# A change to a kernel

A Trainium2 kernel in raw Bass. Each change is traced through the code before it is run; then its result is given, and at the end why.

## The inputs

From the reference program:

~~~python
D_MODEL = 1024
BATCH = 1
SEQ = 256
DEPTH = 2
D_MIX = D_MODEL
N_DIRS = 2
DN_HEADS = 4
DN_DK = 128
DN_DV = 128
DN_KEY = DN_HEADS * DN_DK
DN_VAL = DN_HEADS * DN_DV
DN_CONV = 5
DN_CHUNK = 64
HY_WIDTH = D_MIX - DN_VAL
HY_ORDER = 2
HY_SHORT = 3
HY_EMB = 33
HY_FILTER_HIDDEN = 64
HY_DIRS = 2
HY_FAST_DECAY_PCT = 0.3
HY_SLOW_DECAY_PCT = 1.5
HY_DECAY_TARGET = 1e-2
D_FF = 2816
RMS_EPS = 1e-6
_O_Q = DN_KEY
_O_K = 2 * DN_KEY
_O_V = _O_K + DN_VAL
_O_Z = _O_V + DN_VAL
_O_B = _O_Z + N_DIRS * DN_HEADS
_O_A = _O_B + N_DIRS * DN_HEADS
D_IN = _O_A + 3 * HY_WIDTH
IN_SPLITS = (_O_Q, _O_K, _O_V, _O_Z, _O_B, _O_A)
DA_HEADS = 4
DA_QK_DIM = 64
DA_V_DIM = 2 * DA_QK_DIM
RET_HEADS = 4
RET_QK_DIM = 64
RET_V_DIM = 64
RET_CHUNK = 128
SC_WIDTH = 256
SC_GROUPS = 4
CONV_W = 3
REL_BUCKETS = 32
REL_MAX_DIST = 128
ROPE_THETA = 10000.0
Q_BLOCK = 128
EPS = 1e-6
N_BRANCH = 3
DA_QK_W = DA_HEADS * 2 * DA_QK_DIM
DA_V_W = DA_HEADS * DA_V_DIM
RET_QK_W = RET_HEADS * RET_QK_DIM
def setup_inputs(seed=0):
    out = dict(first_inputs(seed))
    for name, value in second_inputs(seed + 1).items():
        if name != "x":
            out[name + "_2"] = value
    return out
def setup_inputs(seed=0):
    import zlib
    import numpy as np
    out = dict(_drawn_inputs(seed))
    spreads = {}
    factors = {'dn_norm': 3.93,
     'hy_f_freq': 8.0,
     'hy_norm': 2.749,
     'ffn2_norm': 4.392,
     'b_gate_2': 8.0,
     'da_q_norm_g_2': 4.211,
     'da_k_norm_g_2': 4.69,
     'da_subln_g_2': 4.041,
     'ret_norm_g_2': 5.753,
     'sc_conv_b_2': 6.973,
     'ffn_conv_b_2': 7.08}
    for name, (base, spread) in spreads.items():
        noise = np.random.default_rng([zlib.crc32(name.encode()), seed]).standard_normal(out[name].shape)
        drawn = base * np.exp(spread * noise) if base else spread * noise
        out[name] = __import__('jax').numpy.asarray(drawn.astype(out[name].dtype))
    for name, factor in factors.items():
        out[name] = (out[name] * factor).astype(out[name].dtype)
    return out
~~~

## The kernel

This version passes the check below. Parts that the changes do not touch are left out, as marked.

~~~python
import math
from contextlib import ExitStack
import numpy as np
import concourse.bass as bass
import concourse.mybir as mybir
F32 = mybir.dt.float32
F32R = mybir.dt.float32r
I32 = mybir.dt.int32
F16 = mybir.dt.float16
ALU = mybir.AluOpType
ACT = mybir.ActivationFunctionType
AX_X = mybir.AxisListType.X
P = 128
D = 1024
L = 256
RB = L // P
KC = D // P
# ... lines 18 to 23 left out
HYW, EMB, HID = 512, 33, 64
# ... lines 25 to 30 left out
BUCKETS, MAX_DIST = 32, 128
# ... lines 32 to 44 left out
def constants():
# ... lines 46 to 103 left out
    half = BUCKETS // 2
# ... lines 105 to 113 left out
    def __init__(self, sem, per, start=0):
        self.sem, self.per, self.start = sem, per, start
    def due(self, l, k):
        return l * self.per + (self.start + k)
class Chain:
    def __init__(self, sem, start, per):
        self.sem, self.start, self.per, self.n = sem, start, per, 0
    def step(self, l):
        self.n += 1
        return l * self.per + (self.start + self.n)
def emit(nc, ins, out, count):
    steps = {}
    with ExitStack() as ctx:
# ... lines 127 to 141 left out
        earlier = masks[:, 0:2 * P].rearrange("p (d n) -> p d n", d=DIRS)
# ... lines 143 to 160 left out
        gain_cols = sb("gain_cols", [P, 10, KC])
        root_tok, root_old = stat[:, 32:34], stat[:, 34:36]
        ss_gained, ss_eps, ss_all = stat[:, 36:38], stat[:, 38:40], stat[:, 40:42]
        gain_now = sb("gain_now", [P, 2, KC])
# ... lines 165 to 198 left out
        skip = at("skip", 83, [P, 2, HYW])
# ... lines 200 to 224 left out
        w_ba = at("w_ba", 58, [P, KC, 16])
        wba_hi = at("wba_hi", 62, [P, KC, 16], F32R)
        wba_lo = at("wba_lo", 62.5, [P, KC, 16], F32R)
        brow = at("brow", 79, [4, HK])
        onehot = at("onehot", 80.5, [BUCKETS, HK])
        gates = at("gates", 0, [P, 24, L])
# ... lines 231 to 251 left out
        yT_hi = at("yT_hi", 60, [P, KC, L], F32R)
        yT_lo = at("yT_lo", 68, [P, KC, L], F32R)
        yacc = at("yacc", 84, [P, KC, L])
        psA = psum("psA", [P, 4, 512])
        psB = psum("psB", [P, 4, 512])
# ... lines 257 to 308 left out
            row_mm=4, row_arg=4, row_exp=4, q_exp=2, q_dec=2, kk_mm=1, attn=4, mt=5,
            masked=24, p_mm=28, q_new=24, t_new=4, u_new=4, tu_mm=20, tu_copy=24,
            v1_mm=2, v1=2, k_dec=2, s_mm=2, s_copy=2, ks_mm=2, rest=2, v2_mm=2, v2=2, o_mm=2,
            o_sq=2, o_ss=2, o_root=2, o_z=2, o_y=2))
        s2 = one_stack(dict(
            cols2_tp=1, cols2=1, lam_sum=1, lam_exp=1, ev_act=8, ev_dve=40, rg_sig=1, gate_sig=24,
# ... lines 315 to 321 stand in the diff
            return (Chain(h, 0, n1), Chain(h, DEPTH * n1 + mid, n2), Chain(h, DEPTH * n1, 0))
        act_chain, dve_chain = chain("act_chain"), chain("dve_chain")
        def raw_half(s, kind):
            u = raw[:, (s // 2) % RAW, :]
            if kind == "A":
                return u.rearrange("p (c n) -> p c n", c=KC)[:, :, (s % 2) * P:(s % 2 + 1) * P]
            return u[:, (s % 2) * HALF:(s % 2 + 1) * HALF]
        def split_half(t, s, kind):
            v = t[:, s % SLOTS, :]
            return v.rearrange("p (c n) -> p c n", c=KC) if kind == "A" else v
        def product(o, a_hi, a_lo, b_hi, b_lo, start, stop, skip=False):
            nc.tensor.matmul(o, a_lo, b_hi, start=start, stop=False, skip_group_check=skip)
            nc.tensor.matmul(o, a_hi, b_lo, start=False, stop=False, skip_group_check=skip)
            return nc.tensor.matmul(o, a_hi, b_hi, start=False, stop=stop, skip_group_check=skip)
# ... lines 336 to 341 stand in the diff
        def evicted(i):
            return by_dve.index(i) + 2
        scratch = nc.dram_tensor("bias_rows", (4, HK), F32, kind="Internal").ap()
        block = ctx.enter_context(nc.Block())
        @block.sync
        def _(sp):
# ... lines 348 to 370 left out
            def layer_params1(l, part):
# ... lines 372 to 377 left out
                elif part == 1:
                    for n, name in enumerate(("hy_f_b1", "hy_f_b2", "hy_f_b3", "hy_f_freq")):
# ... lines 380 to 388 left out
                else:
# ... lines 390 to 393 left out
                    param(skip[:, :, :], ins["hy_skip"][bass.ds(l, 1)].rearrange("o a c -> (o a) c").partition_broadcast(P))
            def layer_params2(l):
                for n, name in enumerate(("da_q_norm_g_2", "da_k_norm_g_2", "ret_norm_g_2")):
# ... lines 397 to 415 left out
            for l in range(DEPTH):
# ... lines 417 to 421 left out
                for i, c0 in enumerate(order):
                    if c0 == 0:
                        by_block = ins["w_in"].rearrange("l (c p) n -> (l c) p n", p=P)
                        unit(l, 0, 33 + i, by_block[bass.ds(l * KC, KC), :, 0:2 * P].rearrange("c p n -> p c n"))
# ... lines 426 to 428 left out
                for i, u in enumerate((2, 3, 0, 1)):
# ... lines 430 to 452 left out
        def _(act):
            A = nc.scalar.activation
            def round_half(st, l, n):
# ... lines 456 to 462 left out
                A(split_half(w_hi, n, kinds[n]), raw_half(n, kinds[n]), ACT.Copy).then_inc(hi_done[st].sem, 1)
# ... lines 464 to 470 left out
            def norm_out_gained(st, l, q, x0):
                square_rows(st, l, x0, 0)
                act.wait_ge(gain_chosen[st].sem, gain_chosen[st].due(l, q // 2))
                for i in range(4):
                    act.wait_ge(n_tp[st].sem, n_tp[st].due(l, 4 * q + i + 1))
                    for kc in (2 * i, 2 * i + 1):
                        ins_ = A(xT_hi[:, kc, :], psA[:, i, (kc % 2) * L:(kc % 2 + 1) * L], ACT.Copy,
# ... lines 478 to 480 left out
            def turned_out(l, x0):
                square_rows(1, l, x0, 0)
                act.wait_ge(gain_kept, 2)
                for i in range(4):
                    act.wait_ge(n_tp[1].sem, n_tp[1].due(l, i + 1))
                    for kc in (2 * i, 2 * i + 1):
                        ins_ = A(xT_hi[:, kc, :], psA[:, i, (kc % 2) * L:(kc % 2 + 1) * L], ACT.Copy,
# ... lines 488 to 535 left out
            def norm_out(st, l, q):
                for i in range(4):
                    act.wait_ge(n_tp[st].sem, n_tp[st].due(l, 4 * q + i + 1))
                    A(xT_hi[:, 2 * i:2 * i + 2, :], psA[:, i, :].rearrange("p (c n) -> p c n", c=2),
                      ACT.Copy).then_inc(n_hi[st].sem, 1)
            def ffn(st, l, f, s0):
                for j in range(NF // 2):
# ... lines 543 to 561 left out
                    for i in range(2):
# ... lines 563 to 566 left out
                        A(hT_hi[:, n, :], hfull[:, i, :], ACT.Copy).then_inc(f_hi[st].sem, 1)
                    if st == 0 and f == 0 and j in (6, 8, 10):
                        mlp_sin(l, j // 2 - 3)
                    if st == 0 and f == 1 and l == DEPTH - 1 and j == 6:
                        for h in range(4):
                            act.wait_ge(bias_turned, h + 1)
                            A(hankel[:, h, :], psB[:, 2 + h // 2, (h % 2) * L:(h % 2 + 1) * L], ACT.Copy).then_inc(bias_flat, 1)
# ... lines 574 to 578 left out
            def stack1_mixer(l):
                ch = act_chain[0]
                g = lambda a, b: small[:, a:b]
                for k in range(10):
                    act.wait_ge(s1["spec_mm"].sem, s1["spec_mm"].due(l, k + 1))
                    A(spec[:, k // 5, k % 5, :], psA[:, k % 4, :], ACT.Copy).then_inc(s1["spec"].sem, 1)
                norm_out(0, l, 1)
                for i in range(28):
                    round_half(0, l, 66 + i + AHEAD)
                    if i < 24:
# ... lines 589 to 592 left out
                        else:
                            b = i - 12
                            A(qkvT[:, b, :], psA[:, i % 3, 0:L], ACT.Copy, scale=cols[:, 24 + b:25 + b]).then_inc(s1["conv_mid"].sem, 1)
                    for k in {6: (0, 1), 10: (2, 3), 14: (4,), 15: (5,)}.get(i, ()):
                        act.wait_ge(s1["hy_turned"].sem, s1["hy_turned"].due(l, k + 1))
                        ps = psB[:, k, :] if k < 4 else psA[:, 3, :]
                        A(hynat[:, k % 2, k // 2, :], ps, ACT.Copy).then_inc(s1["hy_nat"].sem, 1)
                    if i >= 24:
                        act.wait_ge(half_used[0].sem, half_used[0].due(l, 66 + i + 1))
                        A(zT[:, i - 24, :], psA[:, i % 3, 0:L], ACT.Copy).then_inc(s1["z_out"].sem, 1)
# ... lines 603 to 633 left out
                for b in range(4):
                    if b % 2 == 0:
                        act.wait_ge(s1["hy_back"].sem, s1["hy_back"].due(l, b // 2 + 1))
                    A(xT_hi[:, 4 + b, :], psA[:, 1 + b // 2 * 2, (b % 2) * L:(b % 2 + 1) * L], ACT.Copy,
                      scale=cols[:, 109 + b:110 + b]).then_inc(s1["y_hi"].sem, 1)
                for k in range(4):
                    act.wait_ge(s1["kv_turned"].sem, s1["kv_turned"].due(l, k + 1))
                    dst = (knat, vnat)[k // 2]
                    A(dst[:, k % 2, :, :], psB[:, k, :].rearrange("p (h n) -> p h n", h=4), ACT.Copy).then_inc(s1["kv_nat"].sem, 1)
# ... lines 643 to 652 left out
                for b in range(1, LEVELS):
                    for k in range(4):
                        act.wait_ge(s1["tu_mm"].sem, s1["tu_mm"].due(l, 4 * (b - 1) + k + 1))
                        A(TU[:, k].rearrange("p a h n -> p (a h) n"), psA[:, k, :].rearrange("p (h n) -> p h n", n=BL), ACT.Copy)\
# ... lines 657 to 661 left out
                for k in (0, 3, 1, 2):
                    A(U[0:BL, k, :, 0:BL], U64[0:BL, k], ACT.Copy)
                    A(U[BL:P, k, :, BL:P], U64[BL:P, k], ACT.Copy).then_inc(s1["tu_copy"].sem, 1)
                for d in range(DIRS):
                    act.wait_ge(s1["s_mm"].sem, s1["s_mm"].due(l, d + 1))
                    A(Sst[:, d, :, :], psA[:, 2 + d, :].rearrange("p (h n) -> p h n", h=4), ACT.Copy).then_inc(s1["s_copy"].sem, 1)
# ... lines 668 to 679 left out
                for p in range(2):
                    act.wait_ge(s1["o_y"].sem, s1["o_y"].due(l, p + 1))
                    A(xT_hi[:, 2 * p:2 * p + 2, :], oy[:, 2 * p:2 * p + 2, :], ACT.Copy).then_inc(s1["y_hi"].sem, 1)
                for k in range(4, 8):
                    round_half(0, l, 94 + k + AHEAD)
            def exp_scores(l, k):
                act.wait_ge(s2["sc_max"].sem, s2["sc_max"].due(l, k + 1))
                ps = psB[:, (k + 2) % 4, :]
                for q, (a, z) in enumerate(((0, L), (L, 3 * P))):
                    n = 2 * k + q
                    ins_ = A(prob[:, k, a:z], ps[:, a:z], ACT.Exp, bias=small[:, 320 + n:321 + n], accum_out=small[:, 336 + n:337 + n])
                ins_.then_inc(s2["sc_exp"].sem, 1)
            def stack2_mixer(l):
                ch = act_chain[1]
                def gate(n):
                    act.wait_ge(s2["ev_dve"].sem, s2["ev_dve"].due(l, evicted(26 + n)))
                    A(gates[:, n, :], gates[:, n, :], ACT.Sigmoid, bias=cols[:, 12 + n:13 + n]).then_inc(s2["gate_sig"].sem, 1)
                for i in range(50):
                    round_half(1, l, i + AHEAD)
                    if i < 8:
                        act.wait_ge(half_used[1].sem, half_used[1].due(l, i + 1))
                        A(qkT[:, i, :], psA[:, i % 2, 0:L], ACT.Copy).then_inc(s2["ev_act"].sem, 1)
                    if i < 6:
                        mixer_root(l, i)
                    if i == 8:
                        act.wait_ge(s2["ev_dve"].sem, s2["ev_dve"].due(l, 1))
# ... lines 706 to 717 left out
                    if 33 <= i < 37:
                        h = i - 33
                        act.wait_ge(s2["a_turned"].sem, s2["a_turned"].due(l, h + 1))
                        A(aT[:, h, :], psB[:, (h + 2) % 4, 0:3 * P], ACT.Copy).then_inc(s2["a_copy"].sem, 1)
# ... lines 722 to 735 left out
                    if i == 42:
                        act.wait_ge(s2["ev_dve"].sem, s2["ev_dve"].due(l, evicted(19)))
# ... lines 738 to 741 left out
                    if i == 46:
                        act.wait_ge(s2["oa_y"].sem, s2["oa_y"].due(l, 1))
                        A(daT_hi[:, :, :], rr2[:, 0:4, :], ACT.Copy).then_inc(s2["o_hi"].sem, 1)
                act.wait_ge(half_used[1].sem, half_used[1].due(l, 50))
                act.wait_ge(s2["or_y"].sem, s2["or_y"].due(l, 1))
                A(xT_hi[:, 4:6, :], rr2[:, 4:6, :], ACT.Copy).then_inc(s2["o_hi"].sem, 1)
                A(xT_hi[:, 6:8, :], sco[:, :, :], ACT.Copy).then_inc(s2["o_hi"].sem, 1)
                for n in (22, 23):
# ... lines 750 to 758 stand in the diff
            for l in range(DEPTH):
                act_chain[0].n = 0
                for n in range(AHEAD):
                    round_half(0, l, n)
                norm_out_gained(0, l, 0, -4)
                ffn(0, l, 0, 0)
# ... lines 765 to 779 left out
        def _(pool):
# ... lines 781 to 800 left out
            for st, kinds in ((0, KIND1), (1, KIND2)):
                for l in range(DEPTH):
                    for n, kind in enumerate(kinds):
                        pool.wait_ge(hi_done[st].sem, hi_done[st].due(l, n + 1))
                        nc.gpsimd.tensor_tensor(split_half(w_lo, n, kind), raw_half(n, kind),
                                                split_half(w_hi, n, kind).bitcast(F32), ALU.subtract)\
# ... lines 807 to 810 left out
        def _(dve):
            V = nc.vector
            def inverse_root(l, ch, dst, total, scale):
                as_int = dst.bitcast(I32)
                V.tensor_scalar(nv, total, scale, EPS, ALU.mult, ALU.add).then_inc(ch.sem, 1)
# ... lines 816 to 818 left out
                V.tensor_scalar(as_int, as_int, -1, 0x5F3759DF, ALU.mult, ALU.add)
                V.tensor_scalar(nv, nv, -0.5, None, ALU.mult).then_inc(ch.sem, 1)
                dve.wait_ge(ch.sem, ch.step(l))
                for k in range(3):
# ... lines 823 to 826 left out
                    V.scalar_tensor_tensor(dst, ny, 1.5, dst, ALU.add, ALU.mult).then_inc(ch.sem, 1)
                    dve.wait_ge(ch.sem, ch.step(l))
            def norm_scale(st, l, q):
# ... lines 830 to 832 left out
                for c in range(2):
                    v = slice(c * 512, (c + 1) * 512)
# ... lines 835 to 837 left out
            def norm_rest(st, l, q):
                for i in range(4):
                    dve.wait_ge(n_hi[st].sem, n_hi[st].due(l, 4 * q + i + 1))
                    v = xT_hi[:, 2 * i:2 * i + 2, :].bitcast(F32)
                    V.tensor_tensor(xT_lo[:, 2 * i:2 * i + 2, :], psA[:, i, :].rearrange("p (c n) -> p c n", c=2), v,
                                    ALU.subtract).then_inc(n_lo[st].sem, 1)
            def norm_gained(st, l, q):
                for i in range(4):
                    dve.wait_ge(n_hi[st].sem, n_hi[st].due(l, 4 * q + i + 1))
                    for kc in (2 * i, 2 * i + 1):
                        ins_ = V.scalar_tensor_tensor(xT_lo[:, kc, :], psA[:, i, (kc % 2) * L:(kc % 2 + 1) * L],
                                                      gain_now[:, q // 2, kc:kc + 1], xT_hi[:, kc, :].bitcast(F32),
                                                      ALU.mult, ALU.subtract)
                    ins_.then_inc(n_lo[st].sem, 1)
            def mixer_gained(l):
                for i in range(4):
                    dve.wait_ge(n_hi[1].sem, n_hi[1].due(l, i + 1))
                    for kc in (2 * i, 2 * i + 1):
                        ins_ = V.scalar_tensor_tensor(xT_lo[:, kc, :], psA[:, i, (kc % 2) * L:(kc % 2 + 1) * L],
                                                      gain_cols[:, 7 + l, kc:kc + 1], xT_hi[:, kc, :].bitcast(F32),
                                                      ALU.mult, ALU.subtract)
# ... lines 859 to 873 left out
            def add_to_x(st, l, q, s, scale):
                for rb in range(RB):
                    for c in range(2):
# ... lines 877 to 882 left out
                        V.scalar_tensor_tensor(v, psB[:, 2 * rb + c, :], by, v, ALU.mult, ALU.add)\
                            .then_inc(x_ready[st].sem, 1)
            def ffn(st, l, f, s0):
                ch = dve_chain[st]
                def convolve(n, i):
                    dve.wait_ge(half_used[st].sem, half_used[st].due(l, s0 + 4 * (n // 2) + i + 1))
                    ps, o = psA[:, i, 0:L], gconv[:, i, :]
# ... lines 890 to 892 left out
                    V.tensor_tensor(ps, ps, root_row[:, :], ALU.mult).then_inc(ch.sem, 1)
                    dve.wait_ge(ch.sem, ch.step(l))
                    V.tensor_scalar(o, ps, c(2), cols[:, 102 + n:103 + n], ALU.mult, ALU.add).then_inc(ch.sem, 1)
                    dve.wait_ge(ch.sem, ch.step(l))
                    V.scalar_tensor_tensor(o[:, 1:L], ps[:, 0:L - 1], c(1), o[:, 1:L], ALU.mult, ALU.add).then_inc(ch.sem, 1)
                    dve.wait_ge(ch.sem, ch.step(l))
                    V.scalar_tensor_tensor(o[:, 2:L], ps[:, 0:L - 2], c(0), o[:, 2:L], ALU.mult, ALU.add)\
# ... lines 900 to 942 left out
            def split_gate_weights(l):
# ... lines 944 to 946 left out
                V.tensor_tensor(wba_lo[:, :, :], w_ba[:, :, :], wba_hi[:, :, :].bitcast(F32), ALU.subtract).then_inc(s1["wba"].sem, 1)
# ... lines 948 to 951 left out
            def mlp_argument(l, k):
# ... lines 953 to 959 left out
                V.tensor_scalar(a, psB[0:HID, 3, 0:L], cols[0:HID, 113 + k:114 + k],
                                                cols[0:HID, 116:117], ALU.add, ALU.mult).then_inc(ch.sem, 1)
                dve.wait_ge(ch.sem, ch.step(l))
                V.tensor_scalar(n, a, 1 / (2 * math.pi), big, ALU.mult, ALU.add).then_inc(ch.sem, 1)
                dve.wait_ge(ch.sem, ch.step(l))
                V.tensor_scalar(n, n, big, None, ALU.subtract).then_inc(ch.sem, 1)
                dve.wait_ge(ch.sem, ch.step(l))
                for c in (c1, c2, c3):
                    V.scalar_tensor_tensor(a, n, -c, a, ALU.mult, ALU.add).then_inc(ch.sem, 1)
# ... lines 969 to 971 left out
            def filters(l):
                for k in range(4):
                    o, rb = k // 2, k % 2
                    ps = (psA, psB)[o]
# ... lines 976 to 979 left out
                    V.tensor_tensor(b, ps[:, 2 * rb + 1, :], decay[:, rb, 1, :], ALU.mult).then_inc(s1["filt"].sem, 1)
                    dve.wait_ge(s1["filt"].sem, s1["filt"].due(l, 2 * k + 2))
                    V.tensor_tensor(even[:, rb, o, :], f, b, ALU.add).then_inc(s1["even"].sem, 1)
                    dve.wait_ge(s1["even"].sem, s1["even"].due(l, k + 1))
                    V.tensor_tensor(b, f, b, ALU.subtract).then_inc(s1["odd"].sem, 1)
            def convolve1(l, i):
                ch = dve_chain[0]
                dve.wait_ge(s1["conv_mid"].sem, s1["conv_mid"].due(l, i + 1))
                ps = psA[:, i % 3, 0:L]
# ... lines 989 to 1003 left out
            def spectral_product(l, o, b):
# ... lines 1005 to 1018 left out
                V.tensor_tensor(Ysp[:, 2 + b, :], Ysp[:, 2 + b, :], ytmp[:, 1, :], ALU.add).then_inc(s1["y_spec"].sem, 1)
            def hyena_gate(l, o, rb):
# ... lines 1021 to 1025 left out
                V.tensor_tensor(ytmp[:, rb, :], src, skip[:, o, :], ALU.mult).then_inc(ch.sem, 1)
                dve.wait_ge(ch.sem, ch.step(l))
                dve.wait_ge(s1["inv_mm"].sem, s1["inv_mm"].due(l, 2 * o + rb + 1))
                V.tensor_tensor(ytmp[:, rb, :], ytmp[:, rb, :], psB[:, rb, :], ALU.add).then_inc(ch.sem, 1)
                dve.wait_ge(ch.sem, ch.step(l))
                V.tensor_tensor(zz[:, rb, :], ytmp[:, rb, :], hynat[:, rb, 1 + o, :], ALU.mult).then_inc(s1["zz"].sem, 1)
            def stack1_projections(l):
                ch = dve_chain[0]
                for i in range(24):
# ... lines 1035 to 1051 left out
                    if i == 20:
                        for rb in range(RB):
                            alpha = small[:, 312 + 16 * rb:320 + 16 * rb]
                            V.tensor_tensor(small[:, 16 + 8 * rb:24 + 8 * rb], alpha, small[:, 8:16], ALU.add).then_inc(ch.sem, 1)
# ... lines 1056 to 1058 left out
            def deltanet(l):
# ... lines 1060 to 1065 left out
                V.tensor_scalar(g(64, 80), g(48, 64), 1.0, None, ALU.add).then_inc(s1["g_sum"].sem, 1)
                dve.wait_ge(s1["g_sum"].sem, s1["g_sum"].due(l, 1))
                V.tensor_scalar(g(96, 112), g(64, 80), 1.0, None, ALU.subtract).then_inc(ch.sem, 1)
                dve.wait_ge(ch.sem, ch.step(l))
                V.tensor_tensor(g(96, 112), g(48, 64), g(96, 112), ALU.subtract).then_inc(ch.sem, 1)
# ... lines 1071 to 1076 left out
                V.tensor_tensor(g(128, 144), g(128, 144), g(80, 96), ALU.add).then_inc(ch.sem, 1)
                dve.wait_ge(ch.sem, ch.step(l))
                V.scalar_tensor_tensor(g(128, 144), g(16, 32), 0.0, g(128, 144), ALU.max, ALU.add).then_inc(ch.sem, 1)
# ... lines 1080 to 1087 left out
                for b in range(4):
                    dve.wait_ge(s1["y_hi"].sem, s1["y_hi"].due(l, b // 2 * 2 + 2))
                    V.scalar_tensor_tensor(xT_lo[:, 4 + b, :], psA[:, 1 + b // 2 * 2, (b % 2) * L:(b % 2 + 1) * L],
                                           cols[:, 109 + b:110 + b], xT_hi[:, 4 + b, :].bitcast(F32),
                                           ALU.mult, ALU.subtract).then_inc(s1["y_lo"].sem, 1)
                dve.wait_ge(s1["g_cum"].sem, s1["g_cum"].due(l, 1))
                V.tensor_tensor(g(336, 352), psB[:, 0, 0:16], g(352, 368), ALU.add)
                V.tensor_copy(g(200, 216), psB[:, 0, 0:16]).then_inc(ch.sem, 1)
                dve.wait_ge(ch.sem, ch.step(l))
                V.tensor_tensor(g(216, 232), psB[:, 0, 16:32], g(200, 216), ALU.subtract).then_inc(s1["g_decays"].sem, 1)
                dve.wait_ge(tables_loaded, 32)
                for k in range(4):
                    d, c = k // 2, k % 2
                    dve.wait_ge(s1["row_mm"].sem, s1["row_mm"].due(l, k + 1))
                    for h in range(4):
                        n = 336 + 8 * c + 4 * d + h
                        ins_ = V.scalar_tensor_tensor(DT[:, k, h, :], psA[:, k, h * P:(h + 1) * P], g(n, n + 1), earlier[:, d, :],
                                                      ALU.subtract, ALU.min)
# ... lines 1106 to 1114 left out
                four = lambda ps: ps.rearrange("p (h n) -> p h n", h=4)
                diag64 = ident64[:, :].unsqueeze(1).to_broadcast([P, 4, BL])
                dve.wait_ge(s1["kk_mm"].sem, s1["kk_mm"].due(l, 1))
                for k in range(4):
                    dve.wait_ge(s1["row_exp"].sem, s1["row_exp"].due(l, k + 1))
                    for r in (slice(0, BL), slice(BL, P)):
                        ins_ = V.tensor_tensor(MT[r, k, :, :], four(psB[r, k % 2, :])[:, :, r], DT[r, k, :, r], ALU.mult)
                    ins_.then_inc(s1["mt"].sem, 1)
                for k in range(4):
                    d = k // 2
                    r, n = slice(BL * d, BL * d + BL), slice(BL * (1 - d), BL * (2 - d))
                    ins_ = V.tensor_tensor(across[r, k, :, :], four(psB[r, k % 2, :])[:, :, n], DT[r, k, :, n], ALU.mult)
                ins_.then_inc(s1["mt"].sem, 1)
                for k in range(4):
                    dve.wait_ge(s1["masked"].sem, s1["masked"].due(l, k + 1))
                    V.tensor_tensor(U64[:, k], diag64, Mm[0][:, k, :, :], ALU.subtract).then_inc(s1["u_new"].sem, 1)
                    dve.wait_ge(s1["p_mm"].sem, s1["p_mm"].due(l, k + 1))
                    V.tensor_tensor(T[:, k], diag64, four(psA[:, k, 0:L]), ALU.subtract).then_inc(s1["t_new"].sem, 1)
                    V.tensor_tensor(attnT[:, k, :, :], four(psB[:, 2 + k % 2, :]), DT[:, k, :, :], ALU.mult).then_inc(s1["attn"].sem, 1)
                for b in range(1, LEVELS):
                    for k in range(4):
                        dve.wait_ge(s1["p_mm"].sem, s1["p_mm"].due(l, 4 * b + k + 1))
                        V.tensor_tensor(Q[:, k, :, :], diag64, four(psB[:, k, 0:L]), ALU.subtract).then_inc(s1["q_new"].sem, 1)
# ... lines 1138 to 1140 left out
                for c in range(RB):
                    dve.wait_ge(s1["p_mm"].sem, s1["p_mm"].due(l, 26 + c + 1))
                    for d in range(DIRS):
                        r, n = slice(BL * d, BL * d + BL), slice(BL * (1 - d), BL * (2 - d))
# ... lines 1145 to 1155 left out
                for d in range(DIRS):
                    dve.wait_ge(s1["ks_mm"].sem, s1["ks_mm"].due(l, d + 1))
                    for h in range(4):
                        n = 264 + idx(d, 1 - d, h)
                        ins_ = V.scalar_tensor_tensor(Rr[:, d, h, :], psA[:, d, h * P:(h + 1) * P], g(n, n + 1),
                                                      vnat[:, 1 - d, h, :], ALU.mult, ALU.add)
# ... lines 1162 to 1166 left out
                for p in range(2):
                    v = slice(2 * p, 2 * p + 2)
# ... lines 1169 to 1171 left out
                for p in range(2):
                    v = slice(2 * p, 2 * p + 2)
# ... lines 1174 to 1176 left out
                for p in range(2):
                    v = slice(2 * p, 2 * p + 2)
                    dve.wait_ge(s1["y_hi"].sem, s1["y_hi"].due(l, 5 + p))
                    V.tensor_tensor(xT_lo[:, v, :], oy[:, v, :], xT_hi[:, v, :].bitcast(F32), ALU.subtract).then_inc(s1["y_lo"].sem, 1)
            def rotate(l):
# ... lines 1182 to 1184 left out
                for k in range(2):
                    two = lambda n: rotary[:, n, :].unsqueeze(1).to_broadcast([P, 2, L])
                    v = slice(2 * k, 2 * k + 2)
# ... lines 1188 to 1190 left out
                    ins_ = V.tensor_tensor(rqkr[:, v, :], rqkr[:, v, :], rtmp[:, :, :], ALU.add)
# ... lines 1192 to 1195 left out
            def short_convolution(l):
                ch = dve_chain[1]
                dve.wait_ge(s2["ev_dve"].sem, s2["ev_dve"].due(l, evicted(25)))
                for b in range(2):
                    w = lambda k: cols[:, 4 + 2 * k + b:5 + 2 * k + b]
                    o, v = sco[:, b, :], scx[:, b, :]
                    V.tensor_scalar(o, v, w(2), cols[:, 10 + b:11 + b], ALU.mult, ALU.add).then_inc(ch.sem, 1)
                    dve.wait_ge(ch.sem, ch.step(l))
                    V.scalar_tensor_tensor(o[:, 1:L], v[:, 0:L - 1], w(1), o[:, 1:L], ALU.mult, ALU.add).then_inc(ch.sem, 1)
                    dve.wait_ge(ch.sem, ch.step(l))
                    V.scalar_tensor_tensor(o[:, 2:L], v[:, 0:L - 2], w(0), o[:, 2:L], ALU.mult, ALU.add).then_inc(ch.sem, 1)
                    dve.wait_ge(ch.sem, ch.step(l))
                    V.tensor_tensor(o, o, scb[:, b, :], ALU.mult)
            def row_maxima(l, k):
                ch = dve_chain[1]
                ps, m = psB[:, (k + 2) % 4, :], small[:, 304 + 2 * k:306 + 2 * k]
# ... lines 1212 to 1214 left out
                V.tensor_tensor_reduce(ps[:, 0:L], ps[:, 0:L], hankel[:, h, :], 1.0, -1e30, ALU.add, ALU.max, m[:, 0:1])
                V.tensor_tensor_reduce(ps[:, L:3 * P], ps[:, L:3 * P], hankel[:, h, P:L], 1.0, -1e30, ALU.add, ALU.max, m[:, 1:2])\
# ... lines 1217 to 1219 left out
            def weigh_maps(l, h):
# ... lines 1221 to 1227 left out
                for q, (a, z) in enumerate(((0, L), (L, 3 * P))):
                    p0, p1 = prob[:, 2 * h, a:z], prob[:, 2 * h + 1, a:z]
                    V.tensor_scalar(p1, p1, f[:, q + 2:q + 3], None, ALU.mult).then_inc(ch.sem, 1)
                    dve.wait_ge(ch.sem, ch.step(l))
                    ins_ = V.scalar_tensor_tensor(p0, p0, f[:, q:q + 1], p1, ALU.mult, ALU.add)
                ins_.then_inc(s2["sc_a"].sem, 1)
# ... lines 1234 to 1242 stand in the diff
                dve.wait_ge(s2["cols2_tp"].sem, s2["cols2_tp"].due(l, 1))
                V.tensor_copy(cols[:, 0:124], psB[:, 0, 0:124]).then_inc(s2["cols2"].sem, 1)
                dve.wait_ge(param_loaded, l * (16 * NPAR2) + 16 * (DEPTH * NPAR1 + NPAR2))
                lp = g(0, 256).rearrange("p (a b n) -> p a b n", a=2, b=2)
                lq = g(256, 384).rearrange("p (a n) -> p a n", a=2)
                V.tensor_tensor(lq, lp[:, :, 0, :], lp[:, :, 1, :], ALU.mult).then_inc(ch.sem, 1)
                dve.wait_ge(ch.sem, ch.step(l))
                V.tensor_reduce(stat[:, 26:28], lq, AX_X, ALU.add).then_inc(s2["lam_sum"].sem, 1)
# ... lines 1251 to 1253 left out
                done = s2["ev_dve"].sem
# ... lines 1255 to 1261 left out
                for i in range(8, 50):
                    ps = psA[:, projected.index(i) % 2, :] if i in projected else None
                    if i in (8, 10, 16):
                        dve.wait_ge(half_used[1].sem, half_used[1].due(l, i + 2))
                        dst = v_ret[:, :, :] if i == 16 else v_da[:, :, (i - 8) * P:(i - 6) * P]
                        for rb in range(RB):
                            ins_ = V.tensor_scalar(dst[:, rb, :], ps[:, rb * L:(rb + 1) * L], root_tok[:, rb:rb + 1], None, ALU.mult)
                        ins_.then_inc(done, 1)
                    elif 24 <= i < 26:
                        dve.wait_ge(half_used[1].sem, half_used[1].due(l, i + 1))
                        dve.wait_ge(done, s2["ev_dve"].due(l, evicted(i - 2)))
                        V.tensor_tensor(scx[:, i - 24, :], scc[:, i - 24, :], ps[:, 0:L], ALU.mult).then_inc(done, 1)
                    elif i in projected:
                        dve.wait_ge(half_used[1].sem, half_used[1].due(l, i + 1))
                        dst = rqk[:, i - 12, :] if i < 16 else rg[:, i - 18, :] if i < 20 else scb[:, i - 20, :] if i < 22 \
                            else scc[:, i - 22, :] if i < 24 else gates[:, i - 26, :]
                        V.tensor_tensor(dst, ps[:, 0:L], root_twice if 22 <= i < 24 else root, ALU.mult).then_inc(done, 1)
                    if i == 15:
# ... lines 1280 to 1285 left out
                        V.tensor_tensor(stat[:, 30:31], stat[:, 29:30], stat[:, 28:29], ALU.subtract).then_inc(ch.sem, 1)
                        dve.wait_ge(ch.sem, ch.step(l))
                        V.tensor_tensor(stat[:, 30:31], stat[:, 30:31], stat[:, 24:25], ALU.subtract).then_inc(ch.sem, 1)
# ... lines 1289 to 1312 left out
                        V.tensor_tensor(v, v, psA[:, 2, :].rearrange("p (b n) -> p b n", b=2), ALU.mult).then_inc(s2["or_y"].sem, 1)
                    if i == 48:
                        dve.wait_ge(s2["o_hi"].sem, s2["o_hi"].due(l, 1))
                        V.tensor_tensor(daT_lo[:, :, :], rr2[:, 0:4, :], daT_hi[:, :, :].bitcast(F32), ALU.subtract)\
                            .then_inc(s2["o_lo"].sem, 1)
                dve.wait_ge(s2["o_hi"].sem, s2["o_hi"].due(l, 2))
                V.tensor_tensor(xT_lo[:, 4:6, :], rr2[:, 4:6, :], xT_hi[:, 4:6, :].bitcast(F32), ALU.subtract)
# ... lines 1320 to 1352 stand in the diff
            ins_.then_inc(setup, 1)
            V.memset(brow[:, L:HK], MASKED)
            dve.wait_ge(const_loaded, 16)
            V.tensor_tensor(ident64[:, :], ident[:, 0:BL], ident[:, BL:P], ALU.add)
            dve.wait_ge(bias_mm, 1)
            V.tensor_copy(brow[:, 0:L], psB[0:4, 0, 0:L]).then_inc(bias_row, 1)
            dve.wait_ge(gain_turned, 1)
            V.tensor_copy(gain_cols.rearrange("p a c -> p (a c)"), psB[:, 1, 0:10 * KC]).then_inc(gain_kept, 1)
            V.tensor_copy(gain_now[:, 0, :], psB[:, 1, 0:KC]).then_inc(gain_chosen[0].sem, 1)
# ... lines 1362 to 1391 left out
        def _(pe):
# ... lines 1393 to 1416 left out
            def project_T(st, l, s, o, q=None):
                pe.wait_ge(lo_done[st].sem, lo_done[st].due(l, s + 1))
                hi, lo = split_half(w_hi, s, "A"), split_half(w_lo, s, "A")
                for kc in range(KC):
                    if q is not None and kc % 2 == 0:
                        pe.wait_ge(n_lo[st].sem, n_lo[st].due(l, 4 * q + kc // 2 + 1))
                    ins_ = product(o, hi[:, kc, :], lo[:, kc, :], xT_hi[:, kc, :], xT_lo[:, kc, :], kc == 0, kc == KC - 1)
                ins_.then_inc(half_used[st].sem, 1)
            def project_two(st, l, s, o):
                pe.wait_ge(lo_done[st].sem, lo_done[st].due(l, s + 2))
                two = lambda w: w[:, s % SLOTS:s % SLOTS + 2, :].rearrange("p s (c n) -> p s c n", c=KC)
                hi, lo = two(w_hi), two(w_lo)
                for rb in range(RB):
                    t = slice(rb * P, (rb + 1) * P)
                    for kc in range(KC):
                        ins_ = product(o[:, rb * L:(rb + 1) * L], xT_hi[:, kc, t], xT_lo[:, kc, t], hi[:, :, kc, :], lo[:, :, kc, :],
                                       kc == 0, kc == KC - 1)
                ins_.then_inc(half_used[st].sem, 2)
            def into_x(st, l, s0, a_hi, a_lo, made=None, counted=0, blocks=None, last=False):
                whole = blocks is None
                blocks = range(a_hi.shape[1]) if whole else blocks
                for n, k in enumerate(blocks):
# ... lines 1439 to 1441 left out
                    hi, lo = split_half(w_hi, s0 + n, "B"), split_half(w_lo, s0 + n, "B")
                    starts = n == 0 and (whole or s0 == 94)
                    ends = n == len(blocks) - 1 and (whole or last)
                    for rb in range(RB):
                        t = slice(rb * P, (rb + 1) * P)
                        for c in range(2):
                            v = slice(c * 512, (c + 1) * 512)
                            ins_ = product(psB[:, 2 * rb + c, :], a_hi[:, k, t], a_lo[:, k, t], hi[:, v], lo[:, v], starts, ends)
# ... lines 1450 to 1511 left out
            def turn_hyena(l, k):
# ... lines 1513 to 1515 left out
                ps = psB[:, k, :] if k < 4 else psA[:, 3, :]
                for b in range(4):
                    ins_ = nc.tensor.transpose(ps[:, b * P:(b + 1) * P], hyT[:, 4 * (k // 2) + b, (k % 2) * P:(k % 2 + 1) * P], ident)
# ... lines 1519 to 1587 left out
            def deltanet(l):
# ... lines 1589 to 1669 left out
                part = lambda ps, h: ps[:, h * P:(h + 1) * P]
# ... lines 1671 to 1716 left out
            def scores(l, k):
                h, r = k // 2, slice(64 * (k % 2), 64 * (k % 2) + 64)
                ps = psB[:, (k + 2) % 4, :]
                if k >= 4:
                    pe.wait_ge(s2["sc_exp"].sem, s2["sc_exp"].due(l, k - 3))
                M(ps[:, 0:L], qkT[r, h, P:L], qkT[r, 4 + h, :], start=True, stop=True)
                ins_ = M(ps[:, L:3 * P], qkT[r, h, 0:P], qkT[r, 4 + h, 0:P], start=True, stop=True)
                ins_.then_inc(s2["sc_mm"].sem, 1)
            def turn_attention(l, h):
                pe.wait_ge(s2["sc_a"].sem, s2["sc_a"].due(l, h + 1))
                pe.wait_ge(s2["sc_exp"].sem, s2["sc_exp"].due(l, (6, 6, 8, 8)[h]))
                a, ps = prob[:, 2 * h, :], psB[:, (h + 2) % 4, :]
                nc.tensor.transpose(ps[:, 0:P], a[:, L:3 * P], ident)
                nc.tensor.transpose(ps[:, P:2 * P], a[:, 0:P], ident)
                nc.tensor.transpose(ps[:, 2 * P:3 * P], a[:, P:2 * P], ident).then_inc(s2["a_turned"].sem, 1)
# ... lines 1732 to 1738 left out
            def retention_scores(l, h):
                b, r = h // 2, slice(64 * (h % 2), 64 * (h % 2) + 64)
                ps = psA[:, 2 + h % 2, :]
                if h >= 2:
                    pe.wait_ge(s2["rs_dec"].sem, s2["rs_dec"].due(l, h - 1))
                M(ps[:, 0:L], rqkr[r, 2 + b, 0:P], rqkr[r, b, :], start=True, stop=True)
                M(ps[:, L:3 * P], rqkr[r, 2 + b, P:L], rqkr[r, b, P:L], start=True, stop=True).then_inc(s2["rs_mm"].sem, 1)
            def retain(l):
                pe.wait_ge(s2["rs_dec"].sem, s2["rs_dec"].due(l, 4))
                for h in range(4):
                    b, r = h // 2, slice(64 * (h % 2), 64 * (h % 2) + 64)
# ... lines 1750 to 1754 left out
            def stack2_mixer(l):
                pe.wait_ge(param_loaded, l * (16 * NPAR2) + 16 * (DEPTH * NPAR1 + NPAR2))
                nc.tensor.transpose(psB[:, 0, 0:124], rows[0:124, :], ident[0:124, 0:124]).then_inc(s2["cols2_tp"].sem, 1)
                for n, i in enumerate(projected):
                    if n >= 2:
# ... lines 1760 to 1762 left out
                        else:
                            pe.wait_ge(s2["ev_dve"].sem, s2["ev_dve"].due(l, evicted(before)))
# ... lines 1765 to 1777 left out
                    if i == 20:
                        pe.wait_ge(s2["a_root"].sem, s2["a_root"].due(l, 1))
                        pe.wait_ge(s2["ev_dve"].sem, s2["ev_dve"].due(l, evicted(15)))
# ... lines 1781 to 1802 left out
                        pe.wait_ge(s2["or_sq"].sem, s2["or_sq"].due(l, 1))
                        M(psA[:, 3, :], blockones, sq2[:, 4:6, :].rearrange("p b n -> p (b n)"), start=True, stop=True)\
                            .then_inc(s2["or_ss"].sem, 1)
                    if i in (37, 38):
                        attend(l, i - 37)
                    if i == 40:
                        pe.wait_ge(s2["oa_sq"].sem, s2["oa_sq"].due(l, 1))
# ... lines 1810 to 1816 stand in the diff
                    x_hi, x_lo = (daT_hi, daT_lo) if r == 0 else (xT_hi, xT_lo)
# ... lines 1818 to 1834 stand in the diff
            pe.wait_ge(bias_loaded, 32)
            M(psB[0:4, 0, 0:HK], relb[:, :], onehot[:, :], start=True, stop=True).then_inc(bias_mm, 1)
            pe.wait_ge(gain_rows, 80)
            nc.tensor.transpose(psB[:, 1, 0:10 * KC], rows[0:10 * KC, :], ident[0:10 * KC, 0:10 * KC]).then_inc(gain_turned, 1)
            for l in range(DEPTH):
                turn_rows(0, l, 0, -4)
                ffn(0, l, 0, 0, 0)
# ... lines 1842 to 1875 left out
~~~

## The check

Each version is built for the chip and then run in the instruction-level simulator with its race detector on. The run must end, and the outputs must be finite and agree with the reference within bounds. A version can fail by a data race, a semaphore race, a deadlock, NaN or inf, wrong values, a read of memory that it has not written, or a refusal by the build. The simulator fills memory that was never written with NaN and refuses most reads of bytes that still belong to an earlier tile.

## Change 1, to the kernel above

~~~diff
--- before.py
+++ after.py
@@ -315,7 +315,7 @@
             a_sq=1, a_mm=1, a_root=1, a_qk=1, rot_mm=1, rot=1, sc_mm=8, sc_max=8, sc_exp=8, sc_a=4,
             a_turned=4, a_copy=4, oa_mm=2, oa_sq=1, oa_ss=1, out_root=1, oa_y=1,
             rs_mm=4, rs_dec=4, or_mm=1, or_sq=1, or_ss=1, or_y=1,
-            o_hi=3, o_lo=2, br_mm=3, br=24, y_sum=8, yb_hi=8, yb_lo=8))
+            o_hi=3, o_lo=2, br_mm=9, br=8, y_sum=4, yb_hi=8, yb_lo=8))
         def chain(name):
             h = sem(name)
             n1, n2, mid = count.get(name, (1, 1, 0))
@@ -336,6 +336,7 @@
         def layer(ap, l):
             v = ap[bass.ds(l, 1)]
             return v.rearrange("o a -> (o a)") if len(ap.shape) == 2 else v.rearrange("o a b -> (o a) b")
+        bank_order = ((2, 3, 0, 1), (0, 1, 2, 3), (0, 1, 2, 3))
         by_act = list(range(8))
         projected = [i for i in range(50) if i not in (9, 11, 17)]
         by_dve = [i for i in projected if i not in by_act]
@@ -750,9 +751,10 @@
                     gate(n)
                 for k in range(8):
                     round_half(1, l, 50 + k + AHEAD)
-                for n in range(KC):
-                    act.wait_ge(s2["y_sum"].sem, s2["y_sum"].due(l, n + 1))
-                    A(yT_hi[:, n, :], yacc[:, n, :], ACT.Copy).then_inc(s2["yb_hi"].sem, 1)
+                for b in range(4):
+                    act.wait_ge(s2["y_sum"].sem, s2["y_sum"].due(l, b + 1))
+                    A(yT_hi[:, 2 * b:2 * b + 2, :], psA[:, b, :].rearrange("p (b n) -> p b n", b=2), ACT.Copy)\
+                        .then_inc(s2["yb_hi"].sem, 2)
                 for k in range(8):
                     round_half(1, l, 58 + k + AHEAD)
             act.wait_ge(setup, 1)
@@ -1234,9 +1236,11 @@
             def retention_decay(l, h):
                 dve.wait_ge(s2["rs_mm"].sem, s2["rs_mm"].due(l, h + 1))
                 V.tensor_tensor(iT[h][:, :], psA[:, 2 + h % 2, 0:3 * P], retdecay[:, h, :], ALU.mult).then_inc(s2["rs_dec"].sem, 1)
-            def split_y(l, n):
-                dve.wait_ge(s2["yb_hi"].sem, s2["yb_hi"].due(l, n + 1))
-                V.tensor_tensor(yT_lo[:, n, :], yacc[:, n, :], yT_hi[:, n, :].bitcast(F32), ALU.subtract).then_inc(s2["yb_lo"].sem, 1)
+            def split_y(l, b):
+                v = slice(2 * b, 2 * b + 2)
+                dve.wait_ge(s2["yb_hi"].sem, s2["yb_hi"].due(l, 2 * b + 2))
+                V.tensor_tensor(yT_lo[:, v, :], psA[:, b, :].rearrange("p (b n) -> p b n", b=2), yT_hi[:, v, :].bitcast(F32),
+                                ALU.subtract).then_inc(s2["yb_lo"].sem, 2)
             def stack2_mixer(l):
                 ch = dve_chain[1]
                 g = lambda a, b: small[:, a:b]
@@ -1320,33 +1324,26 @@
                 dve.wait_ge(s2["o_hi"].sem, s2["o_hi"].due(l, 3))
                 V.tensor_tensor(xT_lo[:, 6:8, :], sco[:, :, :], xT_hi[:, 6:8, :].bitcast(F32), ALU.subtract).then_inc(s2["o_lo"].sem, 1)
                 for r in range(3):
-                    for half in range(2):
-                        dve.wait_ge(s2["gate_sig"].sem, s2["gate_sig"].due(l, 8 * r + 4 * half + 4))
-                        if half == 0:
-                            dve.wait_ge(s2["br_mm"].sem, s2["br_mm"].due(l, r + 1))
+                    for n, b in enumerate(bank_order[r]):
+                        dve.wait_ge(s2["gate_sig"].sem, s2["gate_sig"].due(l, 8 * r + 2 * b + 2))
+                        if n < 3:
+                            dve.wait_ge(s2["br_mm"].sem, s2["br_mm"].due(l, 3 * r + n + 1))
                         else:
                             dve.wait_ge(half_used[1].sem, half_used[1].due(l, (53, 55, 57)[r] + 1))
-                        for n in range(4 * half, 4 * half + 4):
-                            ps, v = (psB, psA)[half][:, n % 4, 0:L], gates[:, 8 * r + n, :]
-                            V.tensor_tensor(yacc[:, n, :] if r == 0 else v, v, ps, ALU.mult).then_inc(s2["br"].sem, 1)
+                        ps = (psA, psB, psA)[r][:, b, :].rearrange("p (b n) -> p b n", b=2)
+                        v, y = gates[:, 8 * r + 2 * b:8 * r + 2 * b + 2, :], yacc[:, 2 * b:2 * b + 2, :]
                         if r == 0:
+                            V.tensor_tensor(y, v, ps, ALU.mult).then_inc(s2["br"].sem, 1)
                             continue
-                        for n in range(4 * half, 4 * half + 4):
-                            dve.wait_ge(s2["br"].sem, s2["br"].due(l, 8 * r + n + 1))
-                            ins_ = V.tensor_tensor(yacc[:, n, :], yacc[:, n, :], gates[:, 8 * r + n, :], ALU.add)
-                            if r == 1:
-                                ins_.then_inc(ch.sem, 1)
-                                added = ch.step(l)
-                                if n == 7:
-                                    dve.wait_ge(ch.sem, added)
-                                continue
-                            ins_.then_inc(s2["y_sum"].sem, 1)
-                            if n % 4 == 1:
-                                split_y(l, n - 1)
-                            if n % 4 == 3:
-                                split_y(l, n - 2)
-                                split_y(l, n - 1)
-                                split_y(l, n)
+                        V.tensor_tensor(ps, v, ps, ALU.mult).then_inc(ch.sem, 1)
+                        dve.wait_ge(ch.sem, ch.step(l))
+                        if r == 1:
+                            dve.wait_ge(s2["br"].sem, s2["br"].due(l, bank_order[0].index(b) + 1))
+                            V.tensor_tensor(y, y, ps, ALU.add).then_inc(s2["br"].sem, 1)
+                        else:
+                            dve.wait_ge(s2["br"].sem, s2["br"].due(l, 4 + n + 1))
+                            V.tensor_tensor(ps, y, ps, ALU.add).then_inc(s2["y_sum"].sem, 1)
+                            split_y(l, b)
             V.memset(rows[:, :], 0.0)
             for col, value in ((eps, EPS), (eps64, 64 * EPS), (eps128, 128 * EPS), (stat[:, 3:4], D * EPS * EPS)):
                 ins_ = V.memset(col, value)
@@ -1810,7 +1807,6 @@
                         for k in range(2):
                             ins_ = M(psB[:, k, :], ones, sq2[:, 2 * k:2 * k + 2, :].rearrange("p b n -> p (b n)"), start=True, stop=True)
                         ins_.then_inc(s2["oa_ss"].sem, 1)
-                pe.wait_ge(s2["ev_dve"].sem, s2["ev_dve"].due(l, 40))
                 k = 0
                 for r, n in enumerate((4, 2, 2)):
                     pe.wait_ge(s2["o_lo"].sem, s2["o_lo"].due(l, 1 if r == 0 else 2))
@@ -1818,17 +1814,21 @@
                     for i in range(n):
                         pe.wait_ge(lo_done[1].sem, lo_done[1].due(l, 50 + k + 1))
                         hi, lo = split_half(w_hi, 50 + k, "B"), split_half(w_lo, 50 + k, "B")
-                        for c in range(KC):
-                            if r and i == 0:
-                                pe.wait_ge(s2["br"].sem, s2["br"].due(l, 8 * (r - 1) + c + 1))
-                            o = (psB, psA)[c // 4][:, c % 4, 0:L]
-                            v = slice(c * P, (c + 1) * P)
-                            ins_ = product(o, hi[:, v], lo[:, v], x_hi[:, k, :], x_lo[:, k, :], i == 0, i == n - 1)
-                            if i == n - 1 and c == 3:
+                        for m, b in enumerate(bank_order[r]):
+                            if i == 0 and r == 0 and b == 0:
+                                pe.wait_ge(s2["ev_dve"].sem, s2["ev_dve"].due(l, 40))
+                            if i == 0 and r == 2:
+                                pe.wait_ge(s2["br"].sem, s2["br"].due(l, bank_order[0].index(b) + 1))
+                            for c in (2 * b, 2 * b + 1):
+                                o = (psA, psB, psA)[r][:, b, (c % 2) * L:(c % 2 + 1) * L]
+                                v = slice(c * P, (c + 1) * P)
+                                ins_ = product(o, hi[:, v], lo[:, v], x_hi[:, k, :], x_lo[:, k, :], i == 0 and c % 2 == 0,
+                                               i == n - 1, skip=True)
+                            if i == n - 1 and m < 3:
                                 ins_.then_inc(s2["br_mm"].sem, 1)
                         ins_.then_inc(half_used[1].sem, 1)
                         k += 1
-                pe.wait_ge(s2["br"].sem, s2["br"].due(l, 20))
+                pe.wait_ge(s2["br"].sem, s2["br"].due(l, 8))
                 into_x(1, l, 58, yT_hi, yT_lo, s2["yb_lo"])
             pe.sem_inc(half_used[0].sem, SLOTS)
             pe.wait_ge(const_loaded, 16)
~~~

### Trace

1. Hunks in order.
- Counts per layer: `br_mm` 3→9, `br` 24→8, `y_sum` 8→4; `yb_hi` and `yb_lo` stay 8.
- New `bank_order`: (2,3,0,1) for branch 0, (0,1,2,3) for branches 1 and 2.
- ACT: four copies from `psA[:, b, :]` into two blocks of `yT_hi`, each adding 2 to `yb_hi`.
- DVE `split_y`: works by bank, reads psA, adds 2 to `yb_lo`.
- DVE branch loop: four banks per branch, psA, psB, psA; products in place in PSUM for r=1 and r=2.
- PE: the wait on `ev_dve` 40 moves to r=0, b=0; two 256-column blocks share a bank; one start per bank, `skip=True`; the final `br` wait becomes 8.

2. Do the counts close? `br`: r=0 gives 4 and r=1 gives 4, so 8. `br_mm`: m<3 on the last i of each branch, 3·3=9. `y_sum`: 4. `yb_hi` and `yb_lo`: 4·2=8. The DVE chain formerly advanced 8 times in r=1; it now advances 4 times in r=1 and 4 in r=2, again 8, and every step is paired with an increment. All totals match the new table.

3. Does each DVE wait match the bank PE finished? For r=0, n=0 means bank 2 and waits for `br_mm` 1; PE gives that at i=3, m=0, on the last product of c=5. The middle trip n=2 is bank 0 with `br_mm` 3, given at m=2. The last, n=3, is bank 1 and waits for `half_used` 53+1, carried by the final product of half 53. For r=1 the values are 4, 5, 6 and half 55; for r=2 they are 7, 8, 9 and half 57. TensorE matmuls complete in program order, so each increment covers its bank, and PE does not return to that bank within the branch.

4. Do two accumulation groups in one bank harm each other? At i=0, c=2b issues `product(..., i == 0 and c % 2 == 0, ...)`; only its first matmul starts. The Trainium skill's PSUM page says such a start clears the bits of the whole 2 KiB bank in the quadrants written, here all four. The odd c then begins without start at columns 256 to 511: bits clear, so it overwrites, and its next two matmuls add. At i≥1 nothing starts and both halves add. The start comes before any data of the odd half, so no partial sum is lost. The width is 2·256·4=2048 bytes, exactly one bank.

5. PSUM reuse by PE. Branch 2 returns to psA and waits for `br` `bank_order[0].index(b)+1`: bank 0 needs 3, bank 1 needs 4, bank 2 needs 1, bank 3 needs 2. DVE's r=0 products increment in the order 2,3,0,1, so each value names the reader of that bank. Branch 1 uses psB and has no `br` wait, but r=0 no longer writes or reads psB. `into_x` overwrites psB after `br` 8, which comes from the last r=1 add, the final reader of psB. That closes.

6. The moved wait is the delicate one: may PE write psA 2 and 3 before `ev_dve` 40? `projected.index(49)`=46 puts half 49 in bank 0, and half 48 in bank 1. `evicted(49)` is 38+2=40, so the wait before b=0 covers the bank 0 eviction; bank 1 comes later still. For banks 2 and 3, PE has waited for `o_lo` 1. DVE gives that at i==48, in code printed after the `or_y` instruction which reads `psA[:, 2, :]`. Bank 3 held `or_ss`, the sum behind the root. VectorE is strict FIFO, so a reader issued earlier finishes before the `o_lo` instruction does. The `if` that encloses `or_y` is left out, as are the root lines; the printed position, in front of `if i == 48`, is the basis. Nothing printed reads bank 2 or 3 between `o_lo` 1 and count 40.

7. What did the removed wait guard in psB? oa sums lie in psB 0 and 1. `o_lo` 1 follows `o_hi` 1, which follows `oa_y`, the consumer of that normalisation. PE reaches psB only in r=1, after `ev_dve` 40 and `o_lo` 2, later than before.

8. DVE data dependences. In r=1, `ps = v * ps`, then the chain wait, then the wait for the r=0 value of y: b=0 needs `br` 3, b=3 needs 2. Then `y + ps` goes to y. In r=2, n=b, and the wait 4+n+1 names that bank's r=1 add. The add writes ps and raises `y_sum`. Every same-engine read after write has a semaphore between. Operands: each instruction has one PSUM input, and its PSUM writes are fp32, both legal. Shapes are [128,2,256] throughout.

9. Gates: bank b of r needs sigmoids 8r+2b and 8r+2b+1, and the wait is 8r+2b+2. For the first trip b=2 that is 6; for the last it is 24, supplied by `for n in (22, 23)`. Enough, with ACT producing them in order in the printed parts.

10. Splitting. After `y_sum` b+1 ACT reads psA b and raises `yb_hi` to 2b+2; DVE waits for exactly that, so ACT and DVE never touch the bank together. PE may then be in bank b+1 or beyond. `into_x` receives `yb_lo` as `made`; its wait lines are left out. Steps of 2 make blocks 2b and 2b+1 available at once, so thresholds k+1 are still sound. Once it has consumed all eight blocks, the readers of psA are finished before the next feed-forward writes there.

11. A cycle? PE in r=2 needs only `br`≤4, from DVE r=0. DVE r=0 needs `br_mm`, gates and half 53. DVE in `split_y` waits for ACT, which has already issued its gates and needs halves 50 to 57 consumed at most, work that PE does without y. No loop appears.

12. SBUF aliasing: yacc is still first written after branch 0 nears its end, with PE still reading daT as before; yT_hi is still first written in branch 2. The last yacc read moves earlier, to the DVE add. No new overlap shows.

13. Weighing: no fault follows from the printed lines. The riskiest access is PE's start in psA banks 2 and 3 ahead of `ev_dve` 40, closed by `pe.wait_ge(s2["o_lo"].sem, ...)` and VectorE FIFO order after `or_y`. The second is the shared bank with one start, closed by `i == 0 and c % 2 == 0`. The forecast is that the check passes; the remaining doubt lies in left-out lines.

Verdict before the run: it passes the check (chance of passing: 86 in 100).

### Result

The version passed the check. It also gave the right result on a Trainium2 chip.

## Why change 1 passed

A near version failed with a data race:

~~~text
PsumBankConflict: PSUM bank conflict (core 0): DVE READ(psA) and the earlier Activation READ(psA) both use PSUM bank 0, partitions 0-31, and nothing orders them: the earlier instruction is Activation instruction #1002 and engine DVE is only synchronized with Activation instructions through #1001.
Prior Instruction I-2952 : ACT Activation out=[dt.float32r@yT_hi_130_set+256:[[2048, 128], [1, 256]]] in=[dt.float32@psA_set+256:[[2048, 128], [1, 256]], 0, 1, 0] func=ActivationFunctionType.Copy  update:S[yb_hi]++1
[cut]
~~~

From that version to this one:

~~~diff
--- before.py
+++ after.py
@@ -754,10 +754,6 @@
                 for b in range(4):
                     act.wait_ge(s2["y_sum"].sem, s2["y_sum"].due(l, b + 1))
-                    if b == 0:
-                        for n in range(2):
-                            A(yT_hi[:, n, :], psA[:, 0, n * L:(n + 1) * L], ACT.Copy).then_inc(s2["yb_hi"].sem, 1)
-                    else:
-                        A(yT_hi[:, 2 * b:2 * b + 2, :], psA[:, b, :].rearrange("p (b n) -> p b n", b=2), ACT.Copy)\
-                            .then_inc(s2["yb_hi"].sem, 2)
+                    A(yT_hi[:, 2 * b:2 * b + 2, :], psA[:, b, :].rearrange("p (b n) -> p b n", b=2), ACT.Copy)\
+                        .then_inc(s2["yb_hi"].sem, 2)
                 for k in range(8):
                     round_half(1, l, 58 + k + AHEAD)
@@ -1242,14 +1238,8 @@
                 V.tensor_tensor(iT[h][:, :], psA[:, 2 + h % 2, 0:3 * P], retdecay[:, h, :], ALU.mult).then_inc(s2["rs_dec"].sem, 1)
             def split_y(l, b):
-                if b == 0:
-                    for n in range(2):
-                        dve.wait_ge(s2["yb_hi"].sem, s2["yb_hi"].due(l, n + 1))
-                        V.tensor_tensor(yT_lo[:, n, :], psA[:, 0, n * L:(n + 1) * L], yT_hi[:, n, :].bitcast(F32), ALU.subtract)\
-                            .then_inc(s2["yb_lo"].sem, 1)
-                else:
-                    v = slice(2 * b, 2 * b + 2)
-                    dve.wait_ge(s2["yb_hi"].sem, s2["yb_hi"].due(l, 2 * b + 2))
-                    V.tensor_tensor(yT_lo[:, v, :], psA[:, b, :].rearrange("p (b n) -> p b n", b=2), yT_hi[:, v, :].bitcast(F32),
-                                    ALU.subtract).then_inc(s2["yb_lo"].sem, 2)
+                v = slice(2 * b, 2 * b + 2)
+                dve.wait_ge(s2["yb_hi"].sem, s2["yb_hi"].due(l, 2 * b + 2))
+                V.tensor_tensor(yT_lo[:, v, :], psA[:, b, :].rearrange("p (b n) -> p b n", b=2), yT_hi[:, v, :].bitcast(F32),
+                                ALU.subtract).then_inc(s2["yb_lo"].sem, 2)
             def stack2_mixer(l):
                 ch = dve_chain[1]
~~~

The easiest place to break is the hand-over in `split_y`. After `y_sum` both engines read the same psA bank: ACT copies it into `yT_hi`, then DVE reads it again for `yT_lo`. A PSUM skill page rule decides this: two different engines may not access one bank × quadrant at once, reads against reads included. The message applies the same rule.

Here one ACT instruction reads all of bank b and then adds 2. DVE waits for `s2["yb_hi"].due(l, 2 * b + 2)`, so no ACT read of that bank is left.

The near version split bank 0 into two ACT copies, each adding 1. Its DVE loop waited for `due(l, n + 1)`. At n=0 the value 1 shows only that the first copy is done, while the second copy, `psA_set+256`, may still be reading bank 0. The message names that copy as #1002 and says DVE is synchronised only through #1001. The DVE instruction is not printed; it is likely the n=0 subtract. Disjoint columns do not help, because the bank is the unit.

On the PE side, `i == 0 and c % 2 == 0` gives one start per shared bank, so the second block's start cannot clear the first block's bits.

The trace in hindsight. The forecast was right. Step 10 decided it: DVE waits for exactly 2b+2, so ACT has finished with the bank. Step 4 rightly closed the shared-bank start. The totals 8, 9, 4 and 8, the 8 chain steps and `evicted(49)` = 40 recount correctly.

Step 11 says "PE in r=2 needs only `br`≤4". PE there also waits for `o_lo` 2 and for `lo_done` 57 and 58 (50 + k + 1, k = 6, 7). No cycle follows.

Step 6 rested on left-out lines for the `or_y` guard and the reader of `or_ss`. Steps 10, 11 and 12 rested on unseen `into_x` waits, slot waits and buffer offsets. The passing run settles these for the simulator, and the right chip result is separate evidence.

To carry over. When two blocks are packed into one PSUM bank and two engines read it in turn, check that the second engine waits for the first engine's last access to the whole bank, not to its own columns. Check also, where the blocks' accumulation groups are open at once, that no matmul but the first issued there starts.
